# A change to a kernel

A Trainium2 kernel in Tile for eight cores. Each change is traced through the code before it is run; then its result is given, and at the end why.

## The inputs

From the reference program:

~~~python
D_MODEL = 1024
BATCH = 1
SEQ = 512
DEPTH = 1
DEC_BATCH = 1
DEC_SEQ = 1024
PAST_LEN = 128
D_MIX = D_MODEL
D_HYENA = D_MIX // 2
D_RET = D_MIX - D_HYENA
HYENA_ORDER = 2
N_RET_HEADS = 4
RET_HEAD_DIM = D_RET // N_RET_HEADS
RET_CHUNK = 128
D_FF = 2816
FILT_EMB = 33
FILT_BANDS = (FILT_EMB - 1) // 2
FILT_HIDDEN = 64
ROPE_BASE = 10000.0
NORM_EPS = 1e-6
HYENA_TARGET = 1e-2
FAST_DECAY_PCT = 0.3
SLOW_DECAY_PCT = 1.5
D_IN = (HYENA_ORDER + 1) * D_HYENA + 4 * D_RET
kernel_name = 'hybrid_hyena_retention_encoder'
~~~

The reference program's inputs, by name, type and shape, before any split over the cores:

~~~text
x_prompt: bfloat16 [1, 512, 1024]
x_sample: bfloat16 [1, 1024, 1024]
ffn1_pre_g: bfloat16 [1, 1024]
ffn1_w1: bfloat16 [1, 1024, 2816]
ffn1_w3: bfloat16 [1, 1024, 2816]
ffn1_w2: bfloat16 [1, 2816, 1024]
ffn1_post_g: bfloat16 [1, 1024]
mix_pre_g: bfloat16 [1, 1024]
w_in: bfloat16 [1, 1024, 3584]
short_w: bfloat16 [1, 3, 1536]
short_b: bfloat16 [1, 1536]
filt_w1: bfloat16 [1, 33, 64]
filt_b1: bfloat16 [1, 64]
filt_w2: bfloat16 [1, 64, 64]
filt_b2: bfloat16 [1, 64]
filt_w3: bfloat16 [1, 64, 64]
filt_b3: bfloat16 [1, 64]
filt_w4: bfloat16 [1, 64, 2048]
filt_freq: bfloat16 [1, 64]
hyena_bias: bfloat16 [1, 2, 512]
ret_log_decay_f: bfloat16 [1, 4]
ret_log_decay_b: bfloat16 [1, 4]
w_out: bfloat16 [1, 1024, 1024]
mix_post_g: bfloat16 [1, 1024]
ffn2_pre_g: bfloat16 [1, 1024]
ffn2_w1: bfloat16 [1, 1024, 2816]
ffn2_w3: bfloat16 [1, 1024, 2816]
ffn2_w2: bfloat16 [1, 2816, 1024]
ffn2_post_g: bfloat16 [1, 1024]
~~~

## The kernel

This version passes the check below. Parts that the changes do not touch are left out, as marked.

~~~python
import math
from contextlib import ExitStack
import ml_dtypes
import numpy as np
import concourse.bass as bass
import concourse.tile as tile
from concourse import mybir
from concourse.libnrt import ArmIdentity
from concourse.kernels.custom_comms.operand import get_peer_info
from concourse.kernels.custom_comms.mesh import (
    tile_mesh_allgather_device,
    tile_mesh_alltoall_device,
)
BF = mybir.dt.bfloat16
I32 = mybir.dt.int32
F32 = mybir.dt.float32
AF = mybir.ActivationFunctionType
OP = mybir.AluOpType
GROUPS = [list(range(8))]
EPS = 1e-6
D = 1024
FF = 2816
NFT = FF // 128
NT = 192
ALL8 = ("core_a", "core_b", "hbm")
MAGIC = 12582912.0
LNEXP = "natural_log_exp_and_others"
ACT = mybir.EngineType.Activation
def input_shard_spec():
    return {
        "x_prompt": (None, ALL8, None),
        "x_sample": (None, ALL8, None),
        "hyena_bias": (None, None, ALL8),
        "ret_log_decay_f": (None, ("core_a", "core_b")),
        "ret_log_decay_b": (None, ("core_a", "core_b")),
    }
def _bf(a):
    return np.ascontiguousarray(np.asarray(a, dtype=np.float32).astype(ml_dtypes.bfloat16))
def _f32(a):
    return np.ascontiguousarray(np.asarray(a, dtype=np.float32))
def _dft(L):
    H = L // 2
# ... lines 43 to 50 left out
    T = H // 128
    def pack(ms):
        a = np.stack(ms)
        return a.reshape(4, T, 128, H).transpose(2, 0, 1, 3).reshape(128, 4 * T * H)
    return pack([m[o] for o in order]), pack([m[o].T for o in order])
def _tables():
# ... lines 57 to 66 left out
    coef = np.zeros((128, 12, 3))
    for base, L in ((0, 1024), (8, 512)):
        ks = np.concatenate([np.arange(0, L, 2), np.arange(1, L, 2)]) + 0.5
# ... lines 70 to 78 left out
    for j in range(6):
        L = 1024 if j < 4 else 512
# ... lines 81 to 99 left out
    rot = np.zeros((8, 128, 2, 192))
# ... lines 101 to 113 left out
def kernel(tc, ins, outs):
    nc = tc.nc
    pid = nc.partition_id()
    PE, V, S, G, SP = nc.tensor, nc.vector, nc.scalar, nc.gpsimd, nc.sync
    tab = {k: nc.inline_tensor(v, name="tab_" + k) for k, v in _tables().items()}
    stack = ExitStack()
    order = tc.manual_schedule(engines={mybir.EngineType.SP})
    with order, stack, nc.allow_non_contiguous_dma(reason="small vectors"):
        P = stack.enter_context(tc.sbuf_pool(name="persist", bufs=1))
        W = stack.enter_context(tc.sbuf_pool(name="wts", bufs=8))
        N = stack.enter_context(tc.sbuf_pool(name="norm", bufs=2))
# ... lines 125 to 127 left out
        def mmt(shape, dt=F32):
            return psM.tile(shape, dt, name="mm", tag="m")
        def flt(shape, dt=F32):
            return psS.tile(shape, dt, name="fl", tag="s")
        def acct(shape):
            return psA.tile(shape, F32, name="acc", tag="a")
        def sst(shape=(128, NT)):
            return psS.tile(list(shape), F32, name="ss", tag="s")
        def wt(shape):
            return W.tile(shape, BF, name="w", tag="w")
        xs = P.tile([128, D], BF, name="xs", tag="xs")
        xp = P.tile([64, D], BF, name="xp", tag="xp")
        mats = P.tile([128, 768], BF, name="mats")
        ident, mean10, anti, swp, ones, mean7 = (mats[:, i * 128 : (i + 1) * 128] for i in range(6))
        A = stack.enter_context(tc.sbuf_pool(name="act", bufs=4))
        class Ffn:
            def __init__(self, nm, wt):
                self.wt = wt
                self.w1 = ins[nm + "_w1"][0].rearrange("(k p) f -> p k f", p=128)
                self.w3 = ins[nm + "_w3"][0].rearrange("(k p) f -> p k f", p=128)
                self.w2 = ins[nm + "_w2"][0].rearrange("(f p) d -> p f d", p=128)
                self.xg = self.rs = None
                self.Y = [acct([128, 2, NT]) for _ in range(4)]
                self.pend = []
                self.w = {}
                self.hook = lambda half: None
                self.mid = None
            def down(self):
                f, a, w2c, j = self.pend.pop(0)
                for dk in range(8):
                    PE.matmul(
                        self.Y[dk // 2][:, dk % 2, :],
                        w2c[:, j, dk * 128 : (dk + 1) * 128],
                        a[:],
                        start=(f == 0 and dk % 2 == 0),
                        stop=(f == NFT - 1),
                        skip_group_check=True,
                    )
            def load(self, c, part):
                if part == 0:
                    self.w[c] = [self.wt([128, 8, 256]), self.wt([128, 8, 256]), self.wt([128, 2, D])]
                if part < 2:
                    src = (self.w1, self.w3)[part][:, :, c * 256 : (c + 1) * 256]
                else:
                    src = self.w2[:, 2 * c : 2 * c + 2, :]
                SP.dma_start(out=self.w[c][part][:], in_=src)
            def chunk(self, c):
                if c not in self.w:
                    for part in range(3):
                        self.load(c, part)
                for j in range(2):
                    self.tile(c, j)
            def tile(self, c, j):
                w1c, w3c, w2c = self.w[c]
                ps = mmt([128, 2, NT])
                for i, w in enumerate((w1c, w3c)):
                    if i == 1 and self.mid:
                        self.mid()
                        self.mid = None
                    for k in range(8):
                        PE.matmul(ps[:, i, :], w[:, k, j * 128 : (j + 1) * 128], self.xg[:, k, :], start=(k == 0), stop=(k == 7))
                t1 = A.tile([128, NT], F32, name="t1", tag="t1")
                V.tensor_tensor(t1[:], ps[:, 0, :], self.rs[:], OP.mult)
                s = A.tile([128, NT], BF, name="s", tag="s")
                S.activation(s[:], t1[:], AF.Silu)
                a = A.tile([128, NT], BF, name="a", tag="a")
                V.tensor_tensor(a[:], ps[:, 1, :], s[:], OP.mult)
                self.pend.append((2 * c + j, a, w2c, j))
                self.hook(2 * (2 * c + j))
                if len(self.pend) > 2:
                    self.down()
                self.hook(2 * (2 * c + j) + 1)
            def finish(self, filler=None):
                preload(self.pend[-1][1])
                if filler:
                    while len(self.pend) > 1:
                        self.down()
                    filler()
                for dk in range(8):
                    for f, a, w2c, j in self.pend:
                        PE.matmul(
                            self.Y[dk // 2][:, dk % 2, :],
                            w2c[:, j, dk * 128 : (dk + 1) * 128],
                            a[:],
                            start=False,
                            stop=(f == NFT - 1),
                            skip_group_check=True,
                        )
        gst0 = P.tile([8, 128], BF, name="gst0")
        gst = P.tile([40, 128], BF, name="gst")
        gst2 = P.tile([16, 128], BF, name="gst2")
        brow = P.tile([128, 192], BF, name="brow")
        ctab = P.tile([128, 486], F32, name="ctab")
        rot = ctab[:, 0:384].rearrange("p (a b) -> p a b", a=2)
        coef, misc, sel = ctab[:, 384:420], ctab[:, 420:422], ctab[:, 422:486]
        lgt = P.tile([128, 2], BF, name="lgt")
        hbr = P.tile([1, 2, 64], BF, name="hbr")
        wst = ExitStack()
        W1 = wst.enter_context(tc.sbuf_pool(name="wts1", bufs=13))
        Q = wst.enter_context(tc.sbuf_pool(name="filt", bufs=1))
        win = Q.tile([128, 12, 64], F32, name="win")
        zf = Q.tile([66, 2, 768], BF, name="zf", tag="gp")
        fw1 = Q.tile([66, 128], BF, name="fw1")
        fw2 = Q.tile([128, 128], BF, name="fw2")
        fw3 = Q.tile([128, 128], BF, name="fw3")
        fw4 = Q.tile([128, 2, 256], BF, name="fw4")
        def wt1(shape):
            return W1.tile(shape, BF, name="w1", tag="w1")
        names = ["ffn1_pre_g", "ffn1_post_g", "mix_pre_g", "mix_post_g", "ffn2_pre_g", "ffn2_post_g"]
        S.dma_start(out=mats[:, 0:256], in_=tab["mats"][:, 0:256])
        SP.dma_start(out=xs[:], in_=ins["x_sample"][0])
        SP.dma_start(out=xp[:], in_=ins["x_prompt"][0])
        S.dma_start(out=gst0[:], in_=ins[names[0]][0].rearrange("(a b) -> a b", b=128))
        for i, n in enumerate(names[1:]):
            G.dma_start(out=gst[8 * i : 8 * i + 8, :], in_=ins[n][0].rearrange("(a b) -> a b", b=128))
        epsb = P.tile([128, 1], F32, name="epsb")
        one1 = P.tile([128, 1], F32, name="one1")
        dum = P.tile([128, 1], F32, name="dum")
# ... lines 246 to 251 left out
        wz = P.tile([128, 512], BF, name="wz", tag="sq")
# ... lines 253 to 258 left out
        def later(out, in_):
            tiny.append((out, in_))
# ... lines 261 to 275 left out
        later(ctab[:], tab["ctab"][bass.ds(pid, 1), :, :].rearrange("o p a -> (o p) a"))
        later(win[:], tab["win"][bass.ds(pid, 1), :, :].rearrange("o p (a b) -> (o p) a b", a=12))
        later(hbr[:], ins["hyena_bias"][:, :, :])
        for c in range(4):
            for part in range(3):
                ffn1.load(c, part)
                for _ in range(3):
                    if tiny and (c, part) > (1, 0):
                        o, i_ = tiny.pop(0)
                        SP.dma_start(out=o, in_=i_)
        for i in range(3):
            G.dma_start(out=gst2[3 * i : 3 + 3 * i, :], in_=sw[:, bass.ds((pid // 2) * 128 + 512 * i, 128)])
# ... lines 288 to 292 left out
        for i in range(3):
            G.dma_start(
                out=brow[:, i * 64 : i * 64 + 64], in_=sb[0:1, bass.ds(pid * 64 + 512 * i, 64)].broadcast_to([128, 64])
            )
        xT = P.tile([128, 8, NT], F32, name="xT")
        idf = P.tile([128, 128], F32, name="idf")
        onef = P.tile([128, 128], F32, name="onef")
        G.memset(onef[:], 1.0)
        G.tensor_copy(idf[:], ident)
        gT = P.tile([128, 72], F32, name="gT")
        gps = mmt([128, 8], BF)
        PE.transpose(gps[:], gst0[:], ident[0:8, 0:8])
        V.tensor_copy(gT[:, 0:8], gps[:])
        def rstd_row(out, x, floor):
            l = N.tile([128, NT], F32, name="ln", tag="ln")
            S.activation(l[:], x, AF.Ln, bias=floor)
            S.activation(out, l[:], AF.Exp, scale=-0.5)
        def preload(like):
            with tc.manual_schedule(engines={ACT}):
                S.copy(dum[0 : like.shape[0], :], like[:, 0:1])
                S.preload_act_table_set(LNEXP)
        def tok_sums(ss, sq, k):
            PE.matmul(ss[:], mean10, sq[:, k, :], start=(k == 0), stop=(k == 7))
        def rms(ss, tagn):
            rs = P.tile([128, NT], F32, name="rs" + tagn)
            es = P.tile([128, NT], F32, name="es" + tagn)
            rstd_row(rs[:], ss, epsb[:])
            V.tensor_scalar(es[:], ss, EPS, EPS, OP.add, OP.mult)
            return rs, es
        def keep_clock(w, n):
            ps = mmt([128, 512])
            for _ in range(n):
                PE.matmul(ps[:], w[:, 0, 0:128], w[:, 0, 0:512], start=True, stop=True)
        def first_norm():
            xg = P.tile([128, 8, NT], BF, name="xg1", tag="xg")
            sq = P.tile([128, 8, NT], BF, name="sq1", tag="sq")
            ss = sst()
            banks = []
            for b in range(2):
                ps = psA.tile([128, 4, NT], BF, name="tp", tag="a")
# ... lines 333 to 341 left out
            def rest():
                for k in range(8):
                    tok_sums(ss, sq, k)
                ffn1.rs, ffn1.es = rms(ss[:], "1")
                V.tensor_copy(xT[:, 0:4, :], banks[0][:])
                S.copy(xT[:, 4:8, :], banks[1][:])
            ffn1.xg, ffn1.mid = xg, rest
        def prenorm(x, gcol, tagn):
            xg = P.tile([128, 8, NT], BF, name="xg" + tagn, tag="xg")
            sq = P.tile([128, 8, NT], BF, name="sq" + tagn, tag="sq")
            ss = sst()
            for k in range(8):
# ... lines 354 to 356 left out
                else:
                    S.activation(sq[:, k, :], x[:, k, :], AF.Square)
                tok_sums(ss, sq, k)
            rs, es = rms(ss[:], tagn)
            return xg, rs, es
        def postnorm(Y, x, g, es, tagn):
            sq = P.tile([128, 8, NT], BF, name="sqp" + tagn, tag="sq")
            ss = sst()
            for b in range(4):
                o = sq[:, 2 * b : 2 * b + 2, :]
                S.activation(o, Y[b][:], AF.Square)
                for j in range(2):
                    k = 2 * b + j
                    tok_sums(ss, sq, k)
            sc = N.tile([128, NT], F32, name="sc", tag="sc")
            if es is not None:
                x2 = N.tile([128, NT], F32, name="x2", tag="x2")
                V.tensor_tensor(x2[:], ss[:], es, OP.add)
                rstd_row(sc[:], x2[:], 0.0)
            else:
                rstd_row(sc[:], ss[:], epsb[:])
            for k in range(8):
                t = N.tile([128, NT], F32, name="t", tag="t", bufs=3)
                V.scalar_tensor_tensor(t[:], Y[k // 2][:, k % 2, :], g[:, k : k + 1], sc[:], OP.mult, OP.mult)
                (V if k % 2 == 0 else G).tensor_tensor(x[:, k, :], x[:, k, :], t[:], OP.add)
        lg = P.tile([128, 2], F32, name="lg")
        g05 = P.tile([128, 16], F32, name="g05")
        frq = P.tile([128, 1], F32, name="frq")
        bfr = P.tile([128, 3], F32, name="bfr")
        dsc = P.tile([128, 9, 64], BF, name="dsc")
        TS = P.tile([128, 1920], BF, name="TS", tag="xs")
        TP = P.tile([64, 960], BF, name="TP", tag="xp")
        KT = P.tile([128, 2, 2, 12, 64], BF, name="KT")
        FW = P.tile([128, 10240], BF, name="FW")
        def fview(t, T):
            base, H = (0, 512) if T == 4 else (8192, 256)
            return t[:, base : base + 4 * T * H].rearrange("p (m t h) -> p m t h", m=4, t=T)
        sdg = [wt([128, 6, 256]) for _ in range(2)]
        def side():
# ... lines 396 to 410 left out
            for li, w in enumerate((fw1, fw2, fw3)):
                y = Q.tile([128, 768], F32, name="fy", tag="fy")
# ... lines 413 to 418 left out
                kk = Q.tile([128, 768], F32, name="fk", tag="fk")
                V.tensor_scalar(kk[:], y[:], MAGIC, MAGIC, OP.add, OP.subtract)
                V.tensor_tensor(y[:], y[:], kk[:], OP.subtract)
                two_pi = 2 * math.pi * (1 - 1e-6)
                hi = Q.tile([128, 768], BF, name="fhi", tag="fhi%d" % (li % 2))
                if li < 2:
                    S.activation(kk[:], y[:], AF.Sin, scale=two_pi)
                    lo = Q.tile([128, 768], BF, name="flo", tag="flo")
# ... lines 427 to 432 left out
            hw = Q.tile([128, 12, 4, 64], BF, name="hw", tag="hw")
            ab = Q.tile([128, 12, 256], BF, name="ab", tag="ab")
            for j in range(6):
                yield
                ps = flt([128, 2, 4, 64])
                PE.matmul(ps[:].rearrange("p a b c -> p (a b c)"), h3[:, j * 128 : (j + 1) * 128], fw4[:].rearrange("p a b -> p (a b)"), start=True, stop=True)
                for gr in range(2):
                    V.tensor_tensor(
                        hw[:, 2 * j + gr], ps[:, gr], win[:, 2 * j + gr, :].unsqueeze(1).broadcast_to([128, 4, 64]), OP.mult
                    )
                S.activation(ab[:, 2 * j : 2 * j + 2, :], hw[:, 2 * j : 2 * j + 2].rearrange("p a b c -> p a (b c)"), AF.Abs)
            halves = ((0, 8, 1.0 / 4096), (8, 12, 1.0 / 2048))
            dg = {}
            for (j0, j1, sc) in halves:
                yield
                ss = sst((128, 2))
                for u in range(2):
                    for j in range(j0, j1):
                        PE.matmul(
                            ss[:, u : u + 1],
                            ab[:, j, u * 128 : (u + 1) * 128],
                            ones[:, 0:1],
                            start=(u == 0 and j == j0),
                            stop=(j == j1 - 1),
                            skip_group_check=True,
                        )
                rn = Q.tile([128, 2], F32, name="rn", tag="rn")
                V.reciprocal(rn[:], ss[:])
                V.tensor_scalar(rn[:], rn[:], sc, None, OP.mult)
                dgr = dg[j0] = Q.tile([128, 256], F32, name="dgr", tag="dgr%d" % j0)
                for u in range(2):
                    V.tensor_scalar(dgr[:, u * 128 : (u + 1) * 128], idf[:], rn[:, u : u + 1], None, OP.mult)
            for (j0, j1, sc) in halves:
                yield
                rps = sst((128, 256))
                PE.matmul(rps[:], onef[:], dg[j0][:], start=True, stop=True)
                rnw = Q.tile([128, 256], F32, name="rnw", tag="rnw")
                S.copy(rnw[:], rps[:])
                for jj in range(j0, j1, 2):
                    hj = hw[:, jj : jj + 2].rearrange("p a b c -> p a (b c)")
                    (G if jj % 4 else V).tensor_tensor(hj, hj, rnw[:].unsqueeze(1).broadcast_to([128, 2, 256]), OP.mult)
                row = hw[0:1, j0].rearrange("p (o d) c -> p o d c", d=2)
                V.scalar_tensor_tensor(row[:, :, 0, :], hbr[:], sc, row[:, :, 0, :], OP.mult, OP.add)
                V.memset(row[:, :, 1, :], 0.0)
            yield
            gp = Q.tile([128, 12, 2, 2, 64], BF, name="gp", tag="gp")
            hv = hw[:].rearrange("p j (o d) c -> p j o d c", d=2)
            V.tensor_tensor(gp[:, :, 0], hv[:, :, :, 0, :], hv[:, :, :, 1, :], OP.add)
            V.tensor_tensor(gp[:, :, 1], hv[:, :, :, 0, :], hv[:, :, :, 1, :], OP.subtract)
            gv = gp[:].rearrange("p (j g) a o c -> p j g (a o c)", g=2)
            sd = sdg
            V.tensor_tensor(sd[0][:], gv[:, :, 0, :], gv[:, :, 1, :], OP.add)
            V.tensor_tensor(sd[1][:], gv[:, :, 0, :], gv[:, :, 1, :], OP.subtract)
        steps = side()
        when = (7, 9, 11, 16, 18, 22, 24, 28, 29, 30, 31, 32, 33, 34, 35, 36, 37, 38)
        ffn1.hook = lambda half: next(steps, None) if half in when else None
        with tc.manual_schedule(engines={mybir.EngineType.PE}):
            first_norm()
            for c in range(11):
# ... lines 492 to 494 left out
                if c == 6:
                    for i in range(5):
                        SP.dma_start(out=FW[:, i * 2048 : (i + 1) * 2048], in_=tab["dft_f"][:, i * 2048 : (i + 1) * 2048])
                for j in range(2):
                    ffn1.tile(c, j)
            assert next(steps, 0) == 0
        fsteps = [(T, j0, kt0, eo, kt) for (T, j0, kt0) in ((4, 0, 0), (2, 4, 8)) for eo in range(2) for kt in range(T)]
        fps = {}
        def spectrum(i):
            T, j0, kt0, eo, kt = fsteps[i]
            fv = fview(FW, T)
            ps = fps[i] = mmt([128, 2, 2, 128])
            for pm in range(2):
                for nt in range(T):
                    PE.matmul(
                        ps[:, pm].rearrange("p a b -> p (a b)"),
                        fv[:, 2 * pm + eo, nt, kt * 128 : (kt + 1) * 128],
                        sdg[(eo + pm) % 2][:, j0 + nt, :],
                        start=(nt == 0),
                        stop=(nt == T - 1),
                    )
        def twiddle(i):
            T, j0, kt0, eo, kt = fsteps[i]
            ps = fps.pop(i)
            ki = kt0 + eo * T + kt
            m = A.tile([128, 2, 192], F32, name="mk", tag="mk", bufs=2)
            mv = m[:].rearrange("p a b -> p (a b)")[:, 0:256]
            S.mul(mv, ps[:].rearrange("p a b c -> p (a b c)")[:, 128:384], coef[:, 3 * ki + 1 : 3 * ki + 2])
            for ri in range(2):
                V.scalar_tensor_tensor(
                    KT[:, ri, :, ki, :],
                    ps[:, ri, ri].rearrange("p (o c) -> p o c", o=2),
                    coef[:, 3 * ki + 2 * ri : 3 * ki + 2 * ri + 1],
                    mv[:, 128 - 128 * ri : 256 - 128 * ri].rearrange("p (o c) -> p o c", o=2),
                    OP.mult,
                    OP.add,
                )
        wst.close()
        mst = ExitStack()
        M = mst.enter_context(tc.sbuf_pool(name="mix", bufs=1, reuse_waits="tile"))
        IW = M.tile([128, 10240], BF, name="IW")
        win_ = ins["w_in"][0].rearrange("(k p) c -> p k c", p=128)
        sendH = M.tile([128, 8, 576], BF, name="sendH", tag="c1")
        recvH = M.tile([128, 8, 576], BF, name="recvH", tag="c2")
        xst = ExitStack()
        WX = xst.enter_context(tc.sbuf_pool(name="wtsx", bufs=6, reuse_waits="tile"))
        def win_cols(c0):
            if 1536 <= c0 < 1536 + 6 * 256:
                w = WX.tile([128, 8, 256], BF, name="wx", tag="wx")
            else:
                w = wt([128, 8, 256])
            SP.dma_start(out=w[:], in_=win_[:, :, c0 : c0 + 256])
            return w
        def proj(w, j):
            ps = acct([128, NT])
            for k in range(8):
                PE.matmul(ps[:], w[:, k, j * 128 : (j + 1) * 128], xg2[:, k, :], start=(k == 0), stop=(k == 7))
            return ps
        hw_ = [win_cols(c * 256) for c in range(6)]
        for i in range(5):
            SP.dma_start(out=IW[:, i * 2048 : (i + 1) * 2048], in_=tab["dft_i"][:, i * 2048 : (i + 1) * 2048])
        rw = [win_cols(1536 + c * 256) for c in range(8)]
        def decays():
            nlb = A.tile([128, 1], F32, name="nlb", tag="nlb", bufs=1)
            V.tensor_scalar(nlb[:], lg[:, 1:2], -1.0, None, OP.mult)
            iot = M.tile([128, 960], F32, name="iot", tag="rr")
            G.iota(iot[:], [[1, 960]], base=0, channel_multiplier=-1, allow_small_or_imprecise_dtypes=True)
            for (tl, np_, off, sh, col) in ((TS, 128, 896, 64, 0), (TP, 64, 448, 32, 1)):
                a0, a1 = off - sh, off + np_
                for c0 in range(0, tl.shape[1], 960):
                    io = iot[0:np_, :]
                    mb = A.tile([128, 3], F32, name="mb", tag="mb", bufs=3)
                    V.tensor_scalar(mb[:, 0:1], misc[:, col : col + 1], float(c0 - off), None, OP.add)
                    V.tensor_scalar(mb[:, 1:2], mb[:, 0:1], lg[:, 0:1], None, OP.mult)
                    V.tensor_scalar(mb[:, 2:3], mb[:, 0:1], nlb[:], None, OP.mult)
                    mb = mb[0:np_, :]
                    e0, e1 = min(max(a0 - c0, 0), 960), min(max(a1 - c0, 0), 960)
                    o = tl[:, c0 : c0 + 960]
                    if e0 > 0:
                        S.activation(o[:, 0:e0], io[:, 0:e0], AF.Exp, scale=nlb[0:np_, :], bias=mb[:, 2:3])
                    if e1 < 960:
                        S.activation(o[:, e1:960], io[:, e1:960], AF.Exp, scale=lg[0:np_, 0:1], bias=mb[:, 1:2])
                    if e1 > e0:
                        d = A.tile([128, 2, 192], F32, name="dd", tag="mk", bufs=2)
                        d1, d2 = d[0:np_, 0, 0 : e1 - e0], d[0:np_, 1, 0 : e1 - e0]
                        V.tensor_scalar(d1, io[:, e0:e1], mb[:, 0:1], 0.0, OP.add, OP.max)
                        V.tensor_scalar(d2, io[:, e0:e1], mb[:, 0:1], 0.0, OP.add, OP.min)
                        V.tensor_scalar(d2, d2, nlb[0:np_, :], None, OP.mult)
                        V.scalar_tensor_tensor(d1, d1, lg[0:np_, 0:1], d2, OP.mult, OP.add)
                        S.activation(o[:, e0:e1], d1, AF.Exp)
        with tc.manual_schedule(engines={mybir.EngineType.PE, mybir.EngineType.DVE, ACT}):
            ffn1.finish(lambda: spectrum(0))
            Y, g = ffn1.Y, g05[:, 0:8]
            xg2 = P.tile([128, 8, NT], BF, name="xg2", tag="xg")
            sqa = P.tile([128, 8, NT], BF, name="sqa", tag="sq")
            sqb = M.tile([128, 8, NT], BF, name="sqb", tag="c3")
            for b in range(4):
                S.activation(sqa[:, 2 * b : 2 * b + 2, :], Y[b][:], AF.Square)
            spectrum(1)
            twiddle(0)
            ss = sst()
            for k in range(8):
                tok_sums(ss, sqa, k)
            spectrum(2)
            x2 = N.tile([128, NT], F32, name="x2", tag="x2")
            sc = N.tile([128, NT], F32, name="sc", tag="sc")
            V.tensor_tensor(x2[:], ss[:], ffn1.es[:], OP.add)
            rstd_row(sc[:], x2[:], 0.0)
            twiddle(1)
            spectrum(3)
            twiddle(2)
            ss = sst()
            for p in range(4):
                for k in (2 * p, 2 * p + 1):
                    t = N.tile([128, NT], F32, name="t", tag="t", bufs=3)
                    V.scalar_tensor_tensor(t[:], Y[p][:, k % 2, :], g[:, k : k + 1], sc[:], OP.mult, OP.mult)
                    (V if k % 2 == 0 else G).tensor_tensor(xT[:, k, :], xT[:, k, :], t[:], OP.add)
                for k in (2 * p, 2 * p + 1):
                    S.activation(xg2[:, k, :], xT[:, k, :], AF.Copy, scale=gT[:, 16 + k : 17 + k])
                    if k % 2 == 0 and p < 3:
                        G.tensor_tensor(sqb[:, k, :], xT[:, k, :], xT[:, k, :], OP.mult)
                    else:
                        S.activation(sqb[:, k, :], xT[:, k, :], AF.Square)
                spectrum(4 + p)
                twiddle(3 + p)
                if p:
                    tok_sums(ss, sqb, 2 * p - 2)
                    tok_sums(ss, sqb, 2 * p - 1)
            spectrum(8)
            twiddle(7)
            tok_sums(ss, sqb, 6)
            tok_sums(ss, sqb, 7)
            rs2, es2 = rms(ss[:], "2")
            rs2b = rs2[:].unsqueeze(1).broadcast_to([128, 2, NT])
            for m in range(12):
                ps = proj(hw_[m // 2], m % 2)
                if m < 3:
                    spectrum(9 + m)
                if m < 4:
                    twiddle(8 + m)
                pr = m % 4
                V.tensor_tensor(
                    sendH[:, 2 * pr : 2 * pr + 2, (m // 4) * NT : (m // 4 + 1) * NT],
                    ps[:].unsqueeze(1).broadcast_to([128, 2, NT]),
                    rs2b,
                    OP.mult,
                )
                if m == 4:
                    rt = M.tile([128, 4, NT], F32, name="rt", tag="rt")
                    V.tensor_tensor(rt[:, 0], rot[:, 0], rs2[:], OP.mult)
                    V.tensor_tensor(rt[:, 1], rot[:, 1], rs2[:], OP.mult)
                    for i in range(2):
                        V.scalar_tensor_tensor(rt[:, 2 + i], rt[:, i], 128.0**-0.5, rs2[:], OP.mult, OP.mult)
                if m == 6:
                    decays()
        tile_mesh_alltoall_device(tc, recvH[:], sendH[:], replica_groups=GROUPS)
        sendR = M.tile([128, 8, 544], BF, name="sendR", tag="c3")
        recvR = M.tile([128, 8, 544], BF, name="recvR", tag="rr")
        G.memset(sendR[64:128, :, 416:544], 0.0)
        def rot_in(qk, h):
            ps = proj(rw[2 * qk + h // 2], h % 2)
            ab2 = A.tile([128, 2, NT], BF, name="rab", tag="rab", bufs=3)
            V.tensor_tensor(ab2[:], ps[:].unsqueeze(1).broadcast_to([128, 2, NT]), rt[:, 2 * qk : 2 * qk + 2], OP.mult)
            return ab2
        def rot_out(qk, h, ab2):
            ps2 = mmt([128, NT])
            PE.matmul(ps2[:], ident, ab2[:, 0], start=True, stop=False)
            PE.matmul(ps2[:], swp, ab2[:, 1], start=False, stop=True)
            if qk == 0:
                S.copy(sendR[:, 2 * h : 2 * h + 2, 0:64], ps2[:, 0:128].rearrange("p (a b) -> p a b", a=2))
                S.copy(sendR[:, 2 * h : 2 * h + 2, 64:96], ps2[:, 128:192].rearrange("p (a b) -> p a b", a=2))
            else:
                S.copy(sendR[:, 2 * h : 2 * h + 2, 96:288], ps2[:].unsqueeze(1).broadcast_to([128, 2, NT]))
        prev = None
        for qk in range(2):
# ... lines 670 to 674 left out
        rot_out(*prev)
        wv = rw[4:6]
        for (o, n, c0, np_) in ((0, 128, 288, 128), (128, 64, 416, 64)):
            ps = mmt([128, 512])
            for hh in range(2):
                for k in range(8):
                    PE.matmul(
                        ps[0:np_, hh * 256 : hh * 256 + 256], xg2[:, k, o : o + n], wv[hh][:, k, :], start=(k == 0), stop=(k == 7)
                    )
            for pr in range(2):
                S.copy(
                    sendR[0:np_].rearrange("p (h a) f -> p h a f", a=2)[:, :, pr, c0 : c0 + 128],
                    ps[0:np_, :].rearrange("p (h e) -> p h e", h=4),
                )
        tile_mesh_alltoall_device(tc, recvR[:], sendR[:], replica_groups=GROUPS)
        wo = []
        wout = ins["w_out"][0].rearrange("(k p) d -> p k d", p=128)
        gate = P.tile([1, 2], BF, name="gate")
        SP.dma_start(out=gate[:, 0:1], in_=recvH[0:1, 0, 0:1])
        for i in range(4):
            w = wt([128, 2, D])
            SP.dma_start(out=w[:], in_=wout[:, 2 * i : 2 * i + 2, :])
            wo.append(w)
        SP.dma_start(out=gate[:, 1:2], in_=recvR[0:1, 0, 0:1])
        xst.close()
        H = mst.enter_context(tc.sbuf_pool(name="hy", bufs=1, reuse_waits="tile"))
        uA = M.tile([128, 2, 3, 772], BF, name="uA", tag="c1")
        uS, uP = uA[:, :, :, 0:514], uA[:, :, :, 514:772]
        rv = recvH[:].rearrange("p r (i t) -> p r i t", i=3)
        for (t, Hf, o, n) in ((uS, 512, 0, 128), (uP, 256, 128, 64)):
            G.memset(t[:, :, :, 0:1], 0.0)
            G.tensor_copy(t[:, 0, :, Hf + 1], rv[:, 4, :, o])
            G.tensor_copy(t[:, 1, :, Hf + 1], rv[:, 3, :, o + n - 1])
            for i in range(3):
                V.tensor_copy(t[:, 0, i, 1 : Hf + 1].rearrange("p (r a) -> p r a", r=4), rv[:, 0:4, i, o : o + n])
                c = i * NT + o
                back = recvH[:, 7:3:-1, c + n - 1 : c - 1 : -1] if c > 0 else recvH[:, 7:3:-1, c + n - 1 :: -1]
                V.tensor_copy(t[:, 1, i, 1 : Hf + 1].rearrange("p (r a) -> p r a", r=4), back)
        Z = M.tile([128, 12, 192], BF, name="Z")
        sendY = M.tile([128, 8, NT], BF, name="sendY", tag="c3")
        recvY = M.tile([128, 8, NT], BF, name="recvY", tag="c2")
        sendO = {n: M.tile([128, 8, n], BF, name="sendO%d" % n) for n in (64, 32)}
        recvO = {n: M.tile([128, 8, n], BF, name="recvO%d" % n) for n in (64, 32)}
        def shortconv(T):
            u = uS if T == 4 else uP
            z0 = 0 if T == 4 else 8
            for ab_ in range(2):
                for i0 in range(0, T, 2):
                    ps = mmt([128, 2, 192])
                    for i in (i0, i0 + 1):
                        pv = ps[:, i - i0]
                        PE.matmul(pv, mean7, brow[:], start=(i == i0), stop=False, skip_group_check=True)
                        for s in range(3):
                            b = i * 128 + (s if ab_ == 0 else 2 - s)
                            for i3 in range(3):
                                PE.matmul(
# ... lines 731 to 734 left out
                                    stop=(s == 2),
                                    skip_group_check=True,
                                )
                    z = z0 + ab_ * T + i0
                    S.copy(Z[:, z : z + 2, :], ps[:])
                    yield
        def fold(T, a, b):
            sd = H.tile([128, 2, T, 64], BF, name="sd", tag="sdz%d" % T)
            V.tensor_tensor(sd[:, 0], a, b, OP.add)
            V.tensor_tensor(sd[:, 1], a, b, OP.subtract)
            return sd
        def hyena(T, sd):
            z0, kt0 = (0, 0) if T == 4 else (8, 8)
            fv, iv = fview(FW, T), fview(IW, T)
            psum = acct if T == 4 else flt
            for o in range(2):
                pk = []
                both = flt([128, 2, 2 * T, 64]) if T == 2 else None
                for pm in range(2):
                    ps = both[:, pm] if T == 2 else acct([128, 2 * T, 64])[:]
                    for eo in range(2):
                        for kt in range(T):
                            for nt in range(T):
                                PE.matmul(
                                    ps[:, eo * T + kt, :],
                                    fv[:, 2 * pm + eo, nt, kt * 128 : (kt + 1) * 128],
                                    sd[:, (eo + pm) % 2, nt, :],
                                    start=(nt == 0),
                                    stop=(nt == T - 1),
                                )
                    if T == 4:
                        b = H.tile([128, 2 * T, 64], BF, name="pm", tag="pm%d" % pm)
# ... lines 767 to 769 left out
                if T == 2:
                    b = H.tile([128, 2, 2 * T, 64], BF, name="pmb", tag="pmb")
                    S.copy(b[:], both[:])
                    pk = [b[:, 0], b[:, 1]]
                    yield
                kr, ki = KT[:, 0, o, kt0 : kt0 + 2 * T, :], KT[:, 1, o, kt0 : kt0 + 2 * T, :]
                t = H.tile([128, 4, 2 * T, 64], BF, name="tk", tag="tk%d" % T, bufs=1)
                y = H.tile([128, 2, 2 * T, 64], BF, name="yk", tag="yk%d" % T, bufs=1)
                V.tensor_tensor(t[:, 0], pk[0], kr, OP.mult)
                V.tensor_tensor(t[:, 3], pk[0], ki, OP.mult)
                if T == 4:
                    yield
                V.tensor_tensor(t[:, 1], pk[1], ki, OP.mult)
                V.tensor_tensor(y[:, 0], t[:, 0], t[:, 1], OP.add)
                V.tensor_tensor(t[:, 2], pk[1], kr, OP.mult)
                V.tensor_tensor(y[:, 1], t[:, 2], t[:, 3], OP.subtract)
                yield
                ps = psum([128, 2, T, 64])
                n = 0
                for pm in range(2):
                    for sa in range(2):
                        eo = (sa + pm) % 2
                        for nt in range(T):
                            for kt in range(T):
                                PE.matmul(
                                    ps[:, sa, nt, :],
                                    iv[:, 2 * pm + eo, kt, nt * 128 : (nt + 1) * 128],
                                    y[:, pm, eo * T + kt, :],
                                    start=(n == 0),
                                    stop=(pm == 1 and kt == T - 1),
                                    skip_group_check=True,
                                )
                                n += 1
                e = H.tile([128, T, 64], BF, name="ev", tag="ev%d" % T)
                S.copy(e[:], ps[:, 0])
                yield
                yy = H.tile([128, 2, T, 64], BF, name="yy", tag="yy%d" % T)
                V.tensor_tensor(yy[:, 0], ps[:, 1], e[:], OP.add)
                V.scalar_tensor_tensor(yy[:, 1], ps[:, 1], -1.0, e[:], OP.mult, OP.add)
                yv = yy[:].rearrange("p a t c -> p (a t) c")
                gate = Z[:, z0 : z0 + 2 * T, 64 * (o + 1) : 64 * (o + 2)]
                if o == 0:
                    zz = H.tile([128, 2 * T, 64], BF, name="zz", tag="zz%d" % T)
                    V.tensor_tensor(zz[:], yv, gate, OP.mult)
                    sd = fold(T, zz[:, 0:T], zz[:, T : 2 * T])
                else:
                    zz = H.tile([128, 2 * T, 2, 64], BF, name="zd", tag="zd%d" % T, bufs=1)
                    for u in range(2):
                        V.tensor_tensor(zz[:, :, u, :], yv, gate, OP.mult)
                yield
            if T == 2:
                both = flt([128, 2, 2, 128])
            for ab_ in range(2):
                ps = acct([128, 4, 128])[:] if T == 4 else both[:, ab_]
                for i in range(T):
                    PE.matmul(
                        ps[:, i if ab_ == 0 else T - 1 - i, :],
                        zz[:, ab_ * T + i].rearrange("p a b -> p (a b)"),
                        ident if ab_ == 0 else anti,
                        start=True,
                        stop=True,
                    )
                if T == 4:
# ... lines 833 to 836 left out
        class Ret:
            def __init__(self, T):
                big = T == 4
                self.n, self.kv = (64, 128) if big else (32, 64)
                self.q0, self.k0, self.v0 = (0, 96, 288) if big else (64, 224, 416)
                self.tab = TS if big else TP
                self.big = big
                self.sc, self.sm = {}, {}
                self.o = None
            def score(self, r):
                n, kv = self.n, self.kv
                ps = flt([kv, 8, n]) if not self.big and r % 2 else mmt([kv, 8, n])
                PE.matmul(ps[:], recvR[:, r, self.k0 : self.k0 + kv], recvR[:, :, self.q0 : self.q0 + n], start=True, stop=True)
                self.sc[r] = ps
            def mask(self, r, pool=False):
                n, kv = self.n, self.kv
                sm = H.tile([kv, 8, n], BF, name="sm", tag="sm%d" % n, bufs=4)
                c0 = (7 - r) * kv
                m = self.tab[:, c0 : c0 + 8 * kv].rearrange("p (a b) -> p a b", b=kv)[:, :, 0:n]
                src = self.sc.pop(r)
                eng = V
                if pool:
                    eng = G
                    b = H.tile([kv, 8, n], BF, name="sb", tag="sb%d" % n, bufs=2)
# ... lines 861 to 864 left out
            def out(self, r):
                if self.o is None:
                    self.o = mmt([128, 8 * self.n])
                PE.matmul(
                    self.o[:],
                    recvR[0 : self.kv, r, self.v0 : self.v0 + 128],
                    self.sm.pop(r)[:].rearrange("p a b -> p (a b)"),
                    start=(r == 0),
                    stop=(r == 7),
                )
            def square(self):
                n = self.n
                self.sq = H.tile([128, 8 * n], BF, name="rsq", tag="rsq%d" % n)
                S.activation(self.sq[:], self.o[:], AF.Square)
            def norm(self):
                n = self.n
                ss = flt([128, 8 * n])
                PE.matmul(ss[:], mean7, self.sq[:], start=True, stop=True)
                self.sd = rsd[:, 0:512] if self.big else rsd[:, 512:768]
                S.activation(self.sd, ss[:], AF.Ln, bias=epsb[:])
                S.activation(self.sd, self.sd, AF.Exp, scale=-0.5)
            def gate(self):
                n = self.n
                V.tensor_tensor(
                    sendO[n][:],
                    self.o[:].rearrange("p (a b) -> p a b", a=8),
                    self.sd.rearrange("p (a b) -> p a b", a=8),
                    OP.mult,
                )
        sil = H.tile([128, 4, NT], BF, name="sil")
        gps_ = {}
        def in_gate(h):
            gps_[h] = proj(rw[6 + h // 2], h % 2)
        def out_gate(h):
            ps = gps_.pop(h)
            t1 = A.tile([128, NT], F32, name="t1", tag="t1")
            V.tensor_tensor(t1[:], ps[:], rs2[:], OP.mult)
            S.activation(sil[:, h, :], t1[:], AF.Silu)
        rsd = M.tile([128, 768], F32, name="rsd", tag="rt")
        yR = M.tile([128, 4, NT], BF, name="yR")
        yT = M.tile([128, 4, NT], BF, name="yT")
        with tc.manual_schedule(engines={mybir.EngineType.PE, mybir.EngineType.DVE, ACT}):
            first = lambda T, z: fold(T, Z[:, z : z + T, 0:64], Z[:, z + T : z + 2 * T, 0:64])
            for _ in shortconv(4):
# ... lines 909 to 915 left out
            def start2():
                ch[2] = hyena(2, first(2, 8))
            def put_gate(h):
                out_gate(h)
            def send():
                tile_mesh_alltoall_device(tc, recvY[:], sendY[:], replica_groups=GROUPS)
            def take():
                for a in range(2):
                    V.tensor_copy(yT[64 * a : 64 * a + 64], recvY[64 * a : 64 * a + 64].rearrange("p (k a) f -> p k a f", a=2)[:, :, a, :])
            Y2 = []
            def w_out(k, dk, c0=0, c1=NT):
                if not Y2:
                    Y2.extend(acct([128, 2, NT]) for _ in range(4))
                y = yT[:, k, c0:c1] if k < 4 else yR[:, k - 4, c0:c1]
                PE.matmul(
                    Y2[dk // 2][:, dk % 2, c0:c1],
                    wo[k // 2][:, k % 2, dk * 128 : (dk + 1) * 128],
                    y,
                    start=(k == 0 and dk % 2 == 0),
                    stop=(k == 7),
                    skip_group_check=True,
                )
            def send_o(n):
                tile_mesh_alltoall_device(tc, recvO[n][:], sendO[n][:], replica_groups=GROUPS)
            def take_o(n):
                c0 = 0 if n == 64 else 128
                yv = yR[:, :, c0 : c0 + 2 * n].rearrange("p h (a b) -> p h a b", a=2)
                gv = sil[:, :, c0 : c0 + 2 * n].rearrange("p h (a b) -> p h a b", a=2)
                V.tensor_tensor(yv, recvO[n][:].rearrange("p (h a) f -> p h a f", a=2), gv, OP.mult)
            def w_ret(c0, c1):
                for dk in range(8):
                    for k in range(4, 8):
                        w_out(k, dk, c0, c1)
# ... lines 949 to 966 left out
        F = stack.enter_context(tc.sbuf_pool(name="fin", bufs=1, reuse_waits="tile"))
        with tc.manual_schedule(engines={mybir.EngineType.PE}):
# ... lines 969 to 973 left out
        xts = F.tile([128, D], F32, name="xts")
        xtp = F.tile([64, D], F32, name="xtp")
        est = F.tile([128, 2], F32, name="est")
# ... lines 977 to 994 left out
        sF = F.tile([128, D], BF, name="sF")
        pF = F.tile([64, D], BF, name="pF")
        oS = F.tile([128, 8, D], BF, name="oS")
        oP = F.tile([64, 8, D], BF, name="oP")
# ... lines 999 to 1002 left out
        gY = P.tile([128, 8, NT], BF, name="gY", tag="xg")
        sqf = P.tile([128, 8, NT], BF, name="sqf", tag="sq")
# ... lines 1005 to 1014 left out
        scf = F.tile([128, 2], F32, name="scf")
# ... lines 1016 to 1052 left out
        SP.dma_start(out=outs[0][0].rearrange("(r p) d -> p r d", p=64), in_=oP[:])
~~~

## The check

Each version is built for the chip and then run in the instruction-level simulator with its race detector on. The run must end, and the outputs must be finite and agree with the reference within bounds. A version can fail by a data race, a semaphore race, a deadlock, NaN or inf, wrong values, a read of memory that it has not written, or a refusal by the build. The simulator fills memory that was never written with NaN and refuses most reads of bytes that still belong to an earlier tile. Tile gives a tile its slot at its first write; tiles of one tag take their slots in the order in which the code first writes them, while other ready work may be reordered; a deadlock over slots is found when the kernel is built.

## Change 1, to the kernel above

~~~diff
--- before.py
+++ after.py
@@ -500,26 +500,31 @@
             assert next(steps, 0) == 0
         fsteps = [(T, j0, kt0, eo, kt) for (T, j0, kt0) in ((4, 0, 0), (2, 4, 8)) for eo in range(2) for kt in range(T)]
         fps = {}
-        def spectrum(i):
+        def spectrum(i, pms=(0, 1)):
             T, j0, kt0, eo, kt = fsteps[i]
             fv = fview(FW, T)
-            ps = fps[i] = mmt([128, 2, 2, 128])
-            for pm in range(2):
+            if pms[0] == 0:
+                fps[i] = mmt([128, 2, 2, 128])
+            for pm in pms:
                 for nt in range(T):
                     PE.matmul(
-                        ps[:, pm].rearrange("p a b -> p (a b)"),
+                        fps[i][:, pm].rearrange("p a b -> p (a b)"),
                         fv[:, 2 * pm + eo, nt, kt * 128 : (kt + 1) * 128],
                         sdg[(eo + pm) % 2][:, j0 + nt, :],
                         start=(nt == 0),
                         stop=(nt == T - 1),
                     )
-        def twiddle(i):
+        fmk = {}
+        def twiddle_a(i):
             T, j0, kt0, eo, kt = fsteps[i]
-            ps = fps.pop(i)
             ki = kt0 + eo * T + kt
             m = A.tile([128, 2, 192], F32, name="mk", tag="mk", bufs=2)
-            mv = m[:].rearrange("p a b -> p (a b)")[:, 0:256]
-            S.mul(mv, ps[:].rearrange("p a b c -> p (a b c)")[:, 128:384], coef[:, 3 * ki + 1 : 3 * ki + 2])
+            fmk[i] = m[:].rearrange("p a b -> p (a b)")[:, 0:256]
+            S.mul(fmk[i], fps[i][:].rearrange("p a b c -> p (a b c)")[:, 128:384], coef[:, 3 * ki + 1 : 3 * ki + 2])
+        def twiddle_b(i):
+            T, j0, kt0, eo, kt = fsteps[i]
+            ki = kt0 + eo * T + kt
+            ps, mv = fps.pop(i), fmk.pop(i)
             for ri in range(2):
                 V.scalar_tensor_tensor(
                     KT[:, ri, :, ki, :],
@@ -551,14 +556,18 @@
                 PE.matmul(ps[:], w[:, k, j * 128 : (j + 1) * 128], xg2[:, k, :], start=(k == 0), stop=(k == 7))
             return ps
         hw_ = [win_cols(c * 256) for c in range(6)]
+        rw = [win_cols(1536 + c * 256) for c in range(6)]
+        gate = P.tile([1, 2], BF, name="gate")
+        SP.dma_start(out=gate[:, 0:1], in_=recvH[0:1, 0, 0:1])
         for i in range(5):
             SP.dma_start(out=IW[:, i * 2048 : (i + 1) * 2048], in_=tab["dft_i"][:, i * 2048 : (i + 1) * 2048])
-        rw = [win_cols(1536 + c * 256) for c in range(8)]
+        rw += [win_cols(1536 + c * 256) for c in (6, 7)]
+        rt = M.tile([128, 4, NT], F32, name="rt", tag="rt")
+        iot = M.tile([128, 960], F32, name="iot", tag="rr")
+        G.iota(iot[:], [[1, 960]], base=0, channel_multiplier=-1, allow_small_or_imprecise_dtypes=True)
         def decays():
             nlb = A.tile([128, 1], F32, name="nlb", tag="nlb", bufs=1)
             V.tensor_scalar(nlb[:], lg[:, 1:2], -1.0, None, OP.mult)
-            iot = M.tile([128, 960], F32, name="iot", tag="rr")
-            G.iota(iot[:], [[1, 960]], base=0, channel_multiplier=-1, allow_small_or_imprecise_dtypes=True)
             for (tl, np_, off, sh, col) in ((TS, 128, 896, 64, 0), (TP, 64, 448, 32, 1)):
                 a0, a1 = off - sh, off + np_
                 for c0 in range(0, tl.shape[1], 960):
@@ -582,71 +591,91 @@
                         V.tensor_scalar(d2, d2, nlb[0:np_, :], None, OP.mult)
                         V.scalar_tensor_tensor(d1, d1, lg[0:np_, 0:1], d2, OP.mult, OP.add)
                         S.activation(o[:, e0:e1], d1, AF.Exp)
-        with tc.manual_schedule(engines={mybir.EngineType.PE, mybir.EngineType.DVE, ACT}):
+        with tc.manual_schedule(engines={mybir.EngineType.PE, mybir.EngineType.DVE, mybir.EngineType.Pool, ACT}):
             ffn1.finish(lambda: spectrum(0))
             Y, g = ffn1.Y, g05[:, 0:8]
             xg2 = P.tile([128, 8, NT], BF, name="xg2", tag="xg")
             sqa = P.tile([128, 8, NT], BF, name="sqa", tag="sq")
             sqb = M.tile([128, 8, NT], BF, name="sqb", tag="c3")
+            twiddle_a(0)
             for b in range(4):
                 S.activation(sqa[:, 2 * b : 2 * b + 2, :], Y[b][:], AF.Square)
-            spectrum(1)
-            twiddle(0)
             ss = sst()
-            for k in range(8):
+            for k in range(6):
                 tok_sums(ss, sqa, k)
+            spectrum(1, (0,))
+            tok_sums(ss, sqa, 6)
+            tok_sums(ss, sqa, 7)
+            spectrum(1, (1,))
             spectrum(2)
+            twiddle_b(0)
             x2 = N.tile([128, NT], F32, name="x2", tag="x2")
             sc = N.tile([128, NT], F32, name="sc", tag="sc")
             V.tensor_tensor(x2[:], ss[:], ffn1.es[:], OP.add)
             rstd_row(sc[:], x2[:], 0.0)
-            twiddle(1)
             spectrum(3)
-            twiddle(2)
+            twiddle_a(1)
+            twiddle_a(2)
             ss = sst()
             for p in range(4):
                 for k in (2 * p, 2 * p + 1):
                     t = N.tile([128, NT], F32, name="t", tag="t", bufs=3)
                     V.scalar_tensor_tensor(t[:], Y[p][:, k % 2, :], g[:, k : k + 1], sc[:], OP.mult, OP.mult)
-                    (V if k % 2 == 0 else G).tensor_tensor(xT[:, k, :], xT[:, k, :], t[:], OP.add)
+                    (V if k % 2 == 0 or k == 7 else G).tensor_tensor(xT[:, k, :], xT[:, k, :], t[:], OP.add)
                 for k in (2 * p, 2 * p + 1):
+                    if k in (0, 2, 4):
+                        G.tensor_tensor(sqb[:, k, :], xT[:, k, :], xT[:, k, :], OP.mult)
                     S.activation(xg2[:, k, :], xT[:, k, :], AF.Copy, scale=gT[:, 16 + k : 17 + k])
-                    if k % 2 == 0 and p < 3:
-                        G.tensor_tensor(sqb[:, k, :], xT[:, k, :], xT[:, k, :], OP.mult)
-                    else:
+                    if k not in (0, 2, 4):
                         S.activation(sqb[:, k, :], xT[:, k, :], AF.Square)
-                spectrum(4 + p)
-                twiddle(3 + p)
-                if p:
-                    tok_sums(ss, sqb, 2 * p - 2)
-                    tok_sums(ss, sqb, 2 * p - 1)
-            spectrum(8)
-            twiddle(7)
+            hps = {}
+            def h_in(c, ks):
+                if c not in hps:
+                    hps[c] = acct([128, 2, NT])
+                for k in ks:
+                    for j in range(2):
+                        PE.matmul(
+                            hps[c][:, j], hw_[c][:, k, j * 128 : (j + 1) * 128], xg2[:, k, :],
+                            start=(k == 0 and j == 0), stop=(k == 7), skip_group_check=True,
+                        )
+            h_in(0, (0, 1))
+            for p in (1, 2, 3):
+                for c in range(p):
+                    h_in(c, (2 * p, 2 * p + 1))
+                tok_sums(ss, sqb, 2 * p - 2)
+                tok_sums(ss, sqb, 2 * p - 1)
+                if p < 3:
+                    h_in(p, range(2 * p + 2))
             tok_sums(ss, sqb, 6)
             tok_sums(ss, sqb, 7)
-            rs2, es2 = rms(ss[:], "2")
+            h_in(3, range(8))
+            rs2 = P.tile([128, NT], F32, name="rs2")
+            rstd_row(rs2[:], ss[:], epsb[:])
             rs2b = rs2[:].unsqueeze(1).broadcast_to([128, 2, NT])
-            for m in range(12):
-                ps = proj(hw_[m // 2], m % 2)
-                if m < 3:
-                    spectrum(9 + m)
-                if m < 4:
-                    twiddle(8 + m)
-                pr = m % 4
+            twiddle_b(1)
+            twiddle_b(2)
+            twiddle_a(3)
+            spectrum(4)
+            for c in range(6):
+                if c >= 4:
+                    h_in(c, range(8))
                 V.tensor_tensor(
-                    sendH[:, 2 * pr : 2 * pr + 2, (m // 4) * NT : (m // 4 + 1) * NT],
-                    ps[:].unsqueeze(1).broadcast_to([128, 2, NT]),
-                    rs2b,
+                    sendH[:, 4 * (c % 2) : 4 * (c % 2) + 4, (c // 2) * NT : (c // 2 + 1) * NT].rearrange("p (a b) n -> p a b n", a=2),
+                    hps[c][:].unsqueeze(2).broadcast_to([128, 2, 2, NT]),
+                    rs2b.unsqueeze(1).broadcast_to([128, 2, 2, NT]),
                     OP.mult,
                 )
-                if m == 4:
-                    rt = M.tile([128, 4, NT], F32, name="rt", tag="rt")
-                    V.tensor_tensor(rt[:, 0], rot[:, 0], rs2[:], OP.mult)
-                    V.tensor_tensor(rt[:, 1], rot[:, 1], rs2[:], OP.mult)
-                    for i in range(2):
-                        V.scalar_tensor_tensor(rt[:, 2 + i], rt[:, i], 128.0**-0.5, rs2[:], OP.mult, OP.mult)
-                if m == 6:
-                    decays()
+            twiddle_b(3)
+            V.tensor_tensor(rt[:, 0], rot[:, 0], rs2[:], OP.mult)
+            V.tensor_tensor(rt[:, 1], rot[:, 1], rs2[:], OP.mult)
+            for i in range(2):
+                V.scalar_tensor_tensor(rt[:, 2 + i], rt[:, i], 128.0**-0.5, rs2[:], OP.mult, OP.mult)
+            for i in range(4, 12):
+                if i > 4:
+                    spectrum(i)
+                twiddle_a(i)
+                twiddle_b(i)
+            decays()
         tile_mesh_alltoall_device(tc, recvH[:], sendH[:], replica_groups=GROUPS)
         sendR = M.tile([128, 8, 544], BF, name="sendR", tag="c3")
         recvR = M.tile([128, 8, 544], BF, name="recvR", tag="rr")
@@ -689,8 +718,6 @@
         tile_mesh_alltoall_device(tc, recvR[:], sendR[:], replica_groups=GROUPS)
         wo = []
         wout = ins["w_out"][0].rearrange("(k p) d -> p k d", p=128)
-        gate = P.tile([1, 2], BF, name="gate")
-        SP.dma_start(out=gate[:, 0:1], in_=recvH[0:1, 0, 0:1])
         for i in range(4):
             w = wt([128, 2, D])
             SP.dma_start(out=w[:], in_=wout[:, 2 * i : 2 * i + 2, :])
~~~

### Trace

1. The diff, hunk by hunk.
 - `spectrum(i, pms=(0, 1))`: can issue half a step; the PSUM tile (tag "m") is made when `pms[0] == 0`.
 - `twiddle` is split into `twiddle_a` (ScalarE, tag "mk", bufs=2) and `twiddle_b` (VectorE, writes `KT`).
 - Weight loads: `rw` 0-5 now come before IW and 6-7 after. Between them stand the tile `gate` and `SP.dma_start(out=gate[:, 0:1], in_=recvH[0:1, 0, 0:1])`.
 - `rt` and `iot` are created earlier; the iota moves out of `decays()`.
 - The scheduled block gains Pool in its manual engines. The first-norm steps are reordered, and the k=7 add moves to VectorE.
 - `h_in` replaces `proj` for six chunks, in tiles [128, 2, 192] of tag "a". The `sendH` writes become six wide multiplies.
 - `rms` is replaced by a bare `rs2`, so `es2` goes; `decays()` runs last.
 - The `gate` tile and its first DMA are deleted after the second exchange.

2. Half-spectra. For i=1, `spectrum(1, (0,))` makes `fps[1]` and writes half 0; two `tok_sums` into another tile follow; `spectrum(1, (1,))` writes half 1 into the same `fps[1]`. Does the second start flag spoil half 0? By the Trainium skill's PSUM page, a first matmul clears the bank's written bits and not its data. Half 0 is complete by then, and nothing accumulates onto it again. Closed.

3. Slots of tag "m". Its buffer count is in lines left out, so two, the tightest count the old order suggests, is tried. Spectra 0 and 1 fill both. Spectrum 2 waits for `twiddle_b(0)`, which needs only spectrum 0 and `twiddle_a(0)`, and nothing before it on VectorE needs spectrum 2.
 Spectrum 3 waits for `twiddle_b(1)`, behind the p loop on VectorE. That loop needs `sc`, from the first `ss`, whose matmuls precede spectrum 3. Spectrum 4 waits for `twiddle_b(2)`, which follows directly. In the tail, i=5 needs a slot freed by `twiddle_b(3)`, already issued. No cycle.

4. Slots of tag "mk". `twiddle_a(2)` takes the slot of 0, freed by `twiddle_b(0)`, which waits on no later ScalarE work. `twiddle_a(3)` takes that of 1, freed by `twiddle_b(1)`. From i=4 each a/b pair follows the other, and the "dd" tiles of `decays()` come after. Closed.

5. Accumulation in `h_in`. A tile is 2*192*4 = 1536 bytes, inside one 2048-byte bank. At k=0, j=0 the start clears the bank's bits; j=1 has no start, finds its columns clear and overwrites. From k=1 both add, to k=7. For c=1, first call `range(4)`, later calls (4, 5) and (6, 7): each k once. For c=0: (0, 1), (2, 3), (4, 5), (6, 7). For c=2: `range(6)`, then (6, 7). c=3, 4, 5 take all eight at once. Complete.

6. Slots of tag "a". With four slots the `hps` tiles follow the four `Y` tiles. `hps[0]` waits for the squares of `Y[0]` and the k=0, 1 products; neither needs `h_in`. `hps[1]` to `hps[3]` follow `Y[1]` to `Y[3]` likewise. c=4 waits for the c=0 multiply into `sendH`, which needs `rs2`; its `tok_sums` come before `h_in(3)`. c=5 waits for c=1. No cycle.

7. Does the wide `sendH` multiply put the values in the old places? Old m=2c+j wrote slots 4*(c%2)+2j and the next one, at column (m//4)*192. New: a=j, b=copy, start 4*(c%2), column (c//2)*192. For c=0, j=1: slots 2, 3, as for m=1. For c=5, j=1: slots 6, 7, columns 384-575, as for m=11. Only one input is in PSUM, and the three free dims are the count used by `take_o`. Correct.

8. Pool order. For p=0: the add into `xT[:, 1]`, then the square of k=0, whose `xT` comes from VectorE. At p=3, k=6 and k=7 are both added on VectorE, and their squares go to ScalarE. All eight `sqb` columns are written before their sums. `iot` is written by the iota before `decays()` reads it, and `recvR`, same tag "rr", is written after. `rt` is written before `rot_in` reads it. A use of `es2` in left-out lines cannot be judged.

9. Load order. `hw_` takes six of tag "w", `rw` 6-7 take two more, in the same order of first writes as before. `IW` is read only in `hyena`. Neither is needed to fill `sendH`, so holding them back starves nothing.

10. The moved gate: who writes `recvH[0:1, 0, 0:1]` before this read? `recvH` is made as `M.tile([128, 8, 576], BF, name="recvH", tag="c2")`. Between that line and the DMA stand only weight loads, into other tiles. `sendH` is a separate tile. The only writer in the printed lines is `tile_mesh_alltoall_device(tc, recvH[:], sendH[:], ...)`, after the whole scheduled block, hence after the DMA in the code.

11. Could the DMA wait for the exchange, as its placing before IW seems to intend? Dependencies are recorded in the order in which the code makes accesses. The read has no earlier writer, so it gets no wait on the exchange; the exchange, traced later, gets a write-after-read edge on the DMA instead. SP is in manual order, so the DMA stays ahead of IW, and by that edge it cannot slide past the collective. In the old place the same line followed the exchange and had the read-after-write wait; the move drops it.

12. What does the read meet? `recvH` has had no first write, so it has no filled slot. Pool M opens after `wst.close()` with `reuse_waits="tile"`, so the bytes are either never written or those of an earlier tile. Both are a read of contents that are not `recvH`'s. That `gate` feeds no printed arithmetic does not make the read legal. A builder could instead stop on a slotless read against its later writer, which the printed lines do not settle.

13. Weighing. Bank, slot, shape and accumulation changes close in steps 2 to 9. The gate DMA reads `recvH` before its only writer on every schedule. The forecast is a failure by a read of memory not yet written under that tile; a build-time stop over the slotless tile is the less likely form.

Verdict before the run: it reads memory that it has not written, or goes out of bounds (chance of passing: 4 in 100).

### Result

The version read memory that it had not written, or went out of bounds.

~~~text
concourse.bass_interp.WorkerFailure: Worker process crashed during simulation: 1 (exit code 1), 2 (exit code 1), 3 (exit code 1), 4 (exit code 1), 5 (exit code 1), 6 (exit code 1), 7 (exit code 1), 8 (exit code 1)
Worker 1 raised RuntimeError: Attempt to read data for sbuf tensor recvH_1182 (id: 167) accessed memory that's potentially conflicting with
- w1_594 (line 235, id: 99)
(The other workers' errors are in this exception's `raised`, and on stderr.)
~~~

## Trying a fix

Steps 10 to 12 found this fault: recvH_1182 is read by the DMA into gate[:, 0:1] before its exchange, and w1_594 is the earlier tile on those bytes. The read must follow tile_mesh_alltoall_device; moving the loads behind it too keeps them gated.

~~~diff
--- before.py
+++ after.py
@@ -558,9 +558,4 @@
         hw_ = [win_cols(c * 256) for c in range(6)]
         rw = [win_cols(1536 + c * 256) for c in range(6)]
-        gate = P.tile([1, 2], BF, name="gate")
-        SP.dma_start(out=gate[:, 0:1], in_=recvH[0:1, 0, 0:1])
-        for i in range(5):
-            SP.dma_start(out=IW[:, i * 2048 : (i + 1) * 2048], in_=tab["dft_i"][:, i * 2048 : (i + 1) * 2048])
-        rw += [win_cols(1536 + c * 256) for c in (6, 7)]
         rt = M.tile([128, 4, NT], F32, name="rt", tag="rt")
         iot = M.tile([128, 960], F32, name="iot", tag="rr")
@@ -678,4 +673,9 @@
             decays()
         tile_mesh_alltoall_device(tc, recvH[:], sendH[:], replica_groups=GROUPS)
+        gate = P.tile([1, 2], BF, name="gate")
+        SP.dma_start(out=gate[:, 0:1], in_=recvH[0:1, 0, 0:1])
+        for i in range(5):
+            SP.dma_start(out=IW[:, i * 2048 : (i + 1) * 2048], in_=tab["dft_i"][:, i * 2048 : (i + 1) * 2048])
+        rw += [win_cols(1536 + c * 256) for c in (6, 7)]
         sendR = M.tile([128, 8, 544], BF, name="sendR", tag="c3")
         recvR = M.tile([128, 8, 544], BF, name="recvR", tag="rr")
~~~

The gate DMA now has the exchange as its earlier writer and waits for it. SP keeps its order, so IW and rw 6-7 still follow the gate. Nothing in the scheduled block or the exchange needs those loads, and the first-write order of tag "w" is unchanged. IW is first read in hyena. The remaining risk is a fault in the reordered spectra, h_in or Pool work that the early stop hid; a pass is likely. Chance of passing: 86 in 100.

The patched version passed the check.

The pass confirms that the early read of `recvH` was the fault and that no second one lay behind it within the check; the patched version was not run on a chip. The patch cures the fault: the read now follows its writer. It holds the IW and `rw` 6-7 loads behind the first exchange, as the moved gate was likely meant to do. The rest of the change stays.

## Why change 1 failed

The deciding rule is that Tile derives dependencies from accesses in code order, so a read placed before its only printed writer gets no wait on it, and the writer can only be ordered after the read. The check states the other half: most reads of bytes that still belong to an earlier tile are refused. Before the change, the gate's place after both exchanges protected it.

On a chip the DMA would fetch stale bytes into `gate`, which no printed arithmetic uses, and would not hold back the later loads. Numeric harm is not shown (not run); the left-out lines are unseen.

The trace in hindsight. The forecast was right, and steps 10 to 12 decided it. The result settles step 12's two doubts: the bytes were an earlier tile's, and the build did not stop on the slotless read.

Step 3 rested on a guessed buffer count for tag "m", and step 6 on four slots of tag "a", both in left-out lines. The patched version keeps both arrangements and passes, which fits them without proving the counts.

To carry over. When a DMA that serves only as an ordering gate is moved in a Tile kernel, check that the write it is to wait for comes earlier in code order; placed ahead of that write, it gets no wait on it, and if the tile has no other writer, it reads bytes that were never written or that belong to an earlier tile.
